# A change to a kernel

A Trainium2 kernel in raw Bass. Each change is traced through the code before it is run; then its result is given, and at the end why.

## The inputs

From the reference program:

~~~python
D_MODEL = 1024
BATCH = 1
SEQ = 256
DEPTH = 2
N_A_LAYERS = DEPTH // 2
N_B_LAYERS = DEPTH - N_A_LAYERS
RMS_EPS = 1e-6
RWKV_HEAD = 64
RWKV_HEADS = D_MODEL // RWKV_HEAD
LORA_DECAY = 64
LORA_AAA = 64
LORA_MV = 32
LORA_GATE = 160
LNX_EPS = 64e-5
ATT_HEAD = 64
HEADS_PER_GROUP = D_MODEL // ATT_HEAD
DILATED_GROUPS = ((128, 1), (512, 4), (2048, 16))
N_GROUPS = len(DILATED_GROUPS)
BLOCK = 128
ROPE_THETA = 10000.0
Q_WIDTH = N_GROUPS * HEADS_PER_GROUP * ATT_HEAD
O_WIDTH = HEADS_PER_GROUP * ATT_HEAD
D_FF = -(-8 * D_MODEL // (3 * 256)) * 256
kernel_name = "yoco_rwkv7_dilated_window_hybrid"
_drawn_inputs = setup_inputs
def setup_inputs(seed: int = 0) -> dict:
    key = jax.random.key(seed)
    ks = iter(jax.random.split(key, 64))
    D, NA, NB = D_MODEL, N_A_LAYERS, N_B_LAYERS
    nrm = lambda shape, scale: jax.random.normal(next(ks), shape, jnp.float32) * scale
    gain = lambda shape: 1.0 + nrm(shape, 0.02)
    return {
        "x": nrm((BATCH, SEQ, D), 1.0),
        "a_norm_g": gain((NA, D)),
        "a_mu": jax.random.uniform(next(ks), (NA, 6, D), jnp.float32),
        "a_w_r": nrm((NA, D, D), D ** -0.5),
        "a_w_k": nrm((NA, D, D), D ** -0.5),
        "a_w_v": nrm((NA, D, D), D ** -0.5),
        "a_w0": jax.random.uniform(next(ks), (NA, D), jnp.float32, -6.5, -1.5),
        "a_w1": nrm((NA, D, LORA_DECAY), D ** -0.5),
        "a_w2": nrm((NA, LORA_DECAY, D), 0.1 * LORA_DECAY ** -0.5),
        "a_a0": nrm((NA, D), 0.1),
        "a_a1": nrm((NA, D, LORA_AAA), D ** -0.5),
        "a_a2": nrm((NA, LORA_AAA, D), 0.5 * LORA_AAA ** -0.5),
        "a_v0": nrm((NA - 1, D), 0.1),
        "a_v1": nrm((NA - 1, D, LORA_MV), D ** -0.5),
        "a_v2": nrm((NA - 1, LORA_MV, D), 0.5 * LORA_MV ** -0.5),
        "a_g1": nrm((NA, D, LORA_GATE), D ** -0.5),
        "a_g2": nrm((NA, LORA_GATE, D), LORA_GATE ** -0.5),
        "a_k_k": 0.85 + nrm((NA, D), 0.05),
        "a_k_a": 1.0 + nrm((NA, D), 0.05),
        "a_r_k": -0.04 + nrm((NA, RWKV_HEADS, RWKV_HEAD), 0.02),
        "a_lnx_g": gain((NA, D)),
        "a_lnx_b": nrm((NA, D), 0.01),
        "a_w_o": nrm((NA, D, D), D ** -0.5),
        "kv_norm_g": gain((D,)),
        "w_kv": nrm((D, 2 * Q_WIDTH), D ** -0.5),
        "k_norm_g": gain((N_GROUPS, ATT_HEAD)),
        "b_norm_g": gain((NB, D)),
        "b_w_q": nrm((NB, D, Q_WIDTH), D ** -0.5),
        "b_q_norm_g": gain((NB, N_GROUPS, ATT_HEAD)),
        "b_w_o": nrm((NB, O_WIDTH, D), O_WIDTH ** -0.5),
        "f_norm_g": gain((DEPTH, D)),
        "f_w_gu": nrm((DEPTH, D, 2 * D_FF), D ** -0.5),
        "f_w_down": nrm((DEPTH, D_FF, D), D_FF ** -0.5),
    }
def setup_inputs(seed=0):
    import zlib
    import numpy as np
    out = dict(_drawn_inputs(seed))
    spreads = {}
    factors = {'a_w1': 8.0,
     'a_w2': 8.0,
     'a_lnx_g': 5.291,
     'a_lnx_b': 8.0,
     'kv_norm_g': 8.0,
     'k_norm_g': 8.0,
     'b_norm_g': 8.0,
     'b_q_norm_g': 8.0,
     'f_norm_g': 2.877}
    for name, (base, spread) in spreads.items():
        noise = np.random.default_rng([zlib.crc32(name.encode()), seed]).standard_normal(out[name].shape)
        drawn = base * np.exp(spread * noise) if base else spread * noise
        out[name] = __import__('jax').numpy.asarray(drawn.astype(out[name].dtype))
    for name, factor in factors.items():
        out[name] = (out[name] * factor).astype(out[name].dtype)
    return out
~~~

## The kernel

This version passes the check below. Parts that the changes do not touch are left out, as marked.

~~~python
import math
import numpy as np
import concourse.bass as bass
from concourse import mybir
from contextlib import ExitStack
F32 = mybir.dt.float32
I32 = mybir.dt.int32
F32R = mybir.dt.float32r
ALU = mybir.AluOpType
ACT = mybir.ActivationFunctionType
AX = mybir.AxisListType
P = 128
D, T = 1024, 256
KT, RT = D // P, T // P
HD = 64
LW, LG = 64, 160
# ... lines 17 to 20 left out
KAPPA = math.exp(-0.5)
# ... lines 22 to 25 left out
ROWS = ["mu0", "mu1", "mu2", "mu3", "mu4", "mu5", "w0", "a0", "k_k", "k_a", "r_k", "lnx_g", "lnx_b", "norm_g"]
NR = len(ROWS)
# ... lines 28 to 64 left out
def program(nc, ins, out):
    ctx = ExitStack()
    with ctx:
# ... lines 68 to 78 left out
        rows = sb("rows", [P, D])
# ... lines 80 to 90 left out
        wmix = raws.enter_context(nc.sbuf_tensor("wmix", [P, 4, KT * 256], F32))
# ... lines 92 to 97 left out
        g2s = sb("g2s", [P, 2, 256])
        gsm = sb("gsm", [P, 64])
# ... lines 100 to 109 left out
        ident, halves = C("ident"), C("halves")
# ... lines 111 to 118 left out
        bank = [ctx.enter_context(nc.psum_tensor(f"bank{i}", [P, 512], F32)) for i in range(3)]
# ... lines 120 to 124 left out
        bank = [b[:, :] for b in bank]
        names = {}
        def S(name):
            if name not in names:
                names[name] = sem(name)
            return names[name]
        cv = Carve()
        hT = cv.take(KT * T, "p (k t) -> p k t", k=KT)
        dT = cv.take(KT * T, "p (k t) -> p k t", k=KT)
# ... lines 134 to 136 left out
        tg = cv.take(2 * T, "p (k t) -> p k t", k=2)
# ... lines 138 to 153 left out
        Gc = cg.take(4 * 129, "p (q t) -> p q t", q=4)
        E1 = cg.take(4 * 129, "p (q t) -> p q t", q=4)
        En = sz.rearrange("p n t -> p (n t)")
# ... lines 157 to 159 left out
        rn = over_X[:, 512:1024]
# ... lines 161 to 178 left out
        on = cg.take(512, "p (c n i) -> p c n i", c=2, n=2)
# ... lines 180 to 237 left out
        UNITS, RAWS = 6, 3
# ... lines 239 to 253 left out
        asm = gsm
        MS, MV, RS = ([asm[:, a:a + 6] for a in at] for at in ((16, 40), (24, 52), (32, 58)))
        wo_v = wmix[:, :, :].rearrange("p a (b n) -> p (a b) n", n=D)
# ... lines 257 to 259 left out
        WO_PIECES = ((0, 0, wo_g[:, :]), (0, 2, wo_r[:, :]), (0, 4, wo_h[:, :]), (0, 5, wo_e[:, :]), (0, 6, hkq[:, 1, 0, 1024:2048]),
                     (1, 0, slot0[:, 0:1024]), (1, 2, slot0[:, 1024:2048]), (1, 4, slot0[:, 2048:3072]), (1, 6, slot1[:, 0:1024]))
        wo_hi = [h.rearrange("p (k n) -> p k n", n=512) for j, k0, h in WO_PIECES]
        def wo_part(i, of):
            j, k0, h = WO_PIECES[i]
            return of[:, k0:k0 + h.shape[1] // 512, j * 512:(j + 1) * 512]
# ... lines 266 to 272 stand in the diff
        s_wm = [S(f"wmix{i}_loaded") for i in range(4)]
        s_l2 = S("lora2_loaded")
        s_gu = [S(f"gate_up{i}_loaded") for i in range(2)]
        s_dn = [S(f"down{i}_loaded") for i in range(2)]
        s_raw = [S(f"projection_weights{i}_loaded") for i in range(RAWS)]
        s_wo, s_qkg, s_out = S("wo_loaded"), S("qk_gains_loaded"), S("stored")
        block = ctx.enter_context(nc.Block())
        @block.sync
        def _(sp):
            for r in range(RT):
# ... lines 283 to 290 stand in the diff
            wo_rows = ins["a_w_o"][0].rearrange("(g n p) d -> g p n d", p=P, n=2)
            def load_second(c0):
                sp.dma_start(wa2[0:LW, :], ins["a_w2"][0][:, bass.ds(c0, 256)]).then_inc(s_l2, 16)
                sp.dma_start(wa2[LW:P, :], ins["a_a2"][0][:, bass.ds(c0, 256)]).then_inc(s_l2, 16)
                sp.dma_start(g2s[:, 0, :], ins["a_g2"][0][0:P, bass.ds(c0, 256)]).then_inc(s_l2, 16)
                sp.dma_start(g2s[0:LG - P, 1, :], ins["a_g2"][0][P:LG, bass.ds(c0, 256)]).then_inc(s_l2, 16)
# ... lines 297 to 303 left out
            sp.dma_start(cst[:, P:NCONST], ins["const"][:, P:NCONST]).then_inc(s_const, 16)
# ... lines 305 to 323 left out
            def load_ffn(layer, f, b, n, first):
# ... lines 325 to 334 left out
                sp.dma_start(raw[b][:, 2048:3072], ins["f_w_down"][layer][bass.ds(f * P, P), :]).then_inc(s_dn[b], 16)
# ... lines 336 to 351 left out
            def load_half(p, u, fresh):
                if not fresh:
                    sp.wait_ge(S("dve_w_lo"), p * UNITS + (u + 1 - RAWS))
                c0 = p * P
                k0 = u % 2 * (KT // 2)
                for g in range(NG):
                    sp.dma_start(rawh[u % RAWS].rearrange("p (k g n) -> p k g n", g=NG, n=P)[:, :, g, :],
                                 srcs[u // 2][:, k0:k0 + KT // 2, g, bass.ds(c0, P)]).then_inc(s_raw[u % RAWS], 16)
            sp.wait_ge(S("dve_gu_lo"), NF)
            sp.wait_ge(S("dve_dn_lo"), NF)
            for u in range(RAWS):
                load_half(0, u, True)
            sp.wait_ge(S("dve_ffn"), 4)
            for w, n in ((0, "k_norm_g"), (1, "b_q_norm_g")):
                src = ins[n] if w == 0 else ins[n][0]
# ... lines 367 to 374 stand in the diff
            load_gain(0, ins["f_norm_g"][1])
            sp.wait_ge(S("dve_w_lo"), KT * UNITS)
            ffn(1)
            for i in range(4):
                r, cols_ = i // 2, slice(i % 2 * 512, (i % 2 + 1) * 512)
# ... lines 380 to 383 left out
        def _(pe):
            def mm(o, a, b, start=True, stop=True):
                return pe.matmul(o, a, b, start=start, stop=stop)
# ... lines 387 to 389 left out
            def turn_rows(src, n0, tiles=range(RT)):
                for r in tiles:
                    pe.wait_ge(S(src[1]), n0 + r + 1)
                    for j in range(2):
                        for q in range(4):
                            k = 4 * j + q
                            m = pe.transpose(bank[2 * r + j][:, q * P:(q + 1) * P], src[0][:, r, k * P:(k + 1) * P], ident)
                        m.then_inc(S("pe_turned"), 1)
            def turn_half_rows(n0, r):
                for j in range(2):
                    pe.wait_ge(S("dve_hn"), n0 + 2 * r + j + 1)
                    for q in range(4):
                        k = 4 * j + q
                        m = pe.transpose(bank[2 * r + j][:, q * P:(q + 1) * P], fhn[:, r, k * P:(k + 1) * P], ident)
                    m.then_inc(S("pe_turned"), 1)
# ... lines 405 to 412 stand in the diff
            for r in range(RT):
                for j in range(2):
                    if r == 0 and j == 0:
# ... lines 416 to 418 left out
                    for q in range(4):
                        k = 4 * j + q
                        m = pe.transpose(bank[2 * r + j][:, q * P:(q + 1) * P], hn[:, r, k * P:(k + 1) * P], ident)
# ... lines 422 to 424 left out
            pe.wait_ge(S("act_turned"), 2)
            pe.wait_ge(S("dve_turned"), 2)
            for k in range(KT):
# ... lines 428 to 430 left out
                if k % 4 == 3:
                    for s_ in range(4):
                        m = mm(bank[3 + s_][32 * s_:32 * s_ + 32, 0:T], g1s[:, k - 3 + s_, P:LG], xs[2][:, k - 3 + s_, :], k == 3, k == KT - 1)
            m.then_inc(S("pe_lora"), 1)
            pe.wait_ge(s_lora, 32)
# ... lines 436 to 438 left out
                mw = mm(bank[0][0:LW, 0:T], w1s[:, k, :], xs[0][:, k, :], k == 0, k == KT - 1)
                ma = mm(bank[1][LW:P, 0:T], a1s[:, k, :], xs[1][:, k, :], k == 0, k == KT - 1)
            mw.then_inc(S("pe_lora"), 1)
# ... lines 442 to 448 stand in the diff
            def project(b, i, src, name, quarters=range(4)):
                for n, k0 in ((v // 2, v % 2 * (KT // 2)) for v in quarters):
                    for k in range(k0, k0 + KT // 2):
# ... lines 452 to 455 left out
            def project_parts(b, i, hi, parts, name, quarters=range(4)):
                w_parts = [v.rearrange("p (k n) -> p k n", k=KT) for v in (hi, mix_lo[:, i, :])]
                for n, k0 in ((v // 2, v % 2 * (KT // 2)) for v in quarters):
                    for k in range(k0, k0 + KT // 2):
# ... lines 460 to 500 left out
            def group(it, behind=True, ahead=True):
# ... lines 502 to 514 left out
                def turn_norms():
                    pe.wait_ge(S("act_rn"), it + 1)
# ... lines 517 to 547 left out
                for c in range(2):
# ... lines 549 to 553 left out
                    for banks, src, read in ((MB, bP, "dve_mats"), (MK, kP, "act_mats")):
                        if c == 1:
                            pe.wait_ge(S(read), it * 4 + 2)
                        for nn in range(2):
                            for h in range(2):
                                hp = slice(h * HD, (h + 1) * HD)
                                m = mm(bank[banks[h]][:, nn * 256:(nn + 1) * 256], src[hp, nn, c * P:(c + 1) * P],
                                       ar[hp, nn, c, :, :].rearrange("p m t -> p (m t)"))
                                if nn == 1:
                                    m.then_inc(S("pe_mats"), 1)
                def values_fill(l):
                    if l == 0:
                        project(6, 2, xv, "pe_v", range(early, 3))
                    elif l == 1:
                        project(6, 2, xv, "pe_v", range(max(early, 3), 4))
                        for j, src in enumerate((kP, bP)):
                            for n in range(2):
                                m = pe.transpose(bank[4][:, (2 * j + n) * P:(2 * j + n + 1) * P], src[:, n, 0:P], ident)
# ... lines 572 to 585 stand in the diff
                        pe.wait_ge(S("act_v"), it + 1)
                        for c in range(2):
                            for n in range(2):
                                m = pe.transpose(bank[6][:, (2 * c + n) * P:(2 * c + n + 1) * P],
                                                 vT[:, n * T + c * P:n * T + (c + 1) * P], ident)
# ... lines 591 to 673 left out
                for n in range(2):
                    mm(bank[6][:, n * P:(n + 1) * P], ar[:, n, 1, 1, :], St[:, n, :], True, False)
                    for h in range(2):
                        u = 2 * n + h
                        hh = slice(h * HD, (h + 1) * HD)
                        o = hcols(bank[6], u)
                        mm(o, M[:, 4 + u, 3, :], Vn[:, 1, n, hh], False, False)
                        m = mm(o, M[:, 4 + u, 1, :], UUs[:, 1, n, hh], False, h == 1)
                m.then_inc(S("pe_o"), 1)
# ... lines 683 to 689 stand in the diff
            project(7, 1, xk, "pe_k", (1, 2, 3))
            pe.wait_ge(s_const, 16)
            group(0, behind=False)
# ... lines 693 to 790 left out
            def heads(p, b):
                def project_half(u, tiles=range(RT)):
                    what, h = u // 2, u % 2
                    src = qparts if what == 1 else kparts
                    pe.wait_ge(S("act_w_hi"), p * UNITS + (u + 1))
                    if b is None and what < 2:
                        pe.wait_ge(S("dve_aturned"), 2 if u == 0 else 4 * what + 4)
# ... lines 798 to 807 left out
                    pe.wait_ge(S("dve_w_lo"), p * UNITS + (u + 1))
# ... lines 809 to 818 left out
                def scores(r):
# ... lines 820 to 823 left out
                    for g in range(NG):
                        keys, at = (slice(0, T), 0) if g == 0 else (slice(r * P, (r + 1) * P), (g + 1) * P)
                        n = keys.stop - keys.start
                        for h in range(2):
                            hp = slice(h * HD, (h + 1) * HD)
# ... lines 829 to 844 left out
                A, B = p is not None, b is not None
# ... lines 846 to 891 left out
        def _(act):
            def A(o, i, f, **k):
                return act.activation(o, i, f, **k)
# ... lines 895 to 903 left out
            def half_squares(stage, r):
                for j in range(2):
# ... lines 906 to 916 left out
                    A(o, x[:, r, cols], ACT.Square, scale=D ** -0.5, accum_out=small[:, 8 + i:9 + i]).then_inc(S("act_hs"), 1)
# ... lines 918 to 920 left out
            A(scratch0[:, 0:512], x[:, 1, 0:512], ACT.Square, scale=D ** -0.5, accum_out=small[:, 1:2]).then_inc(S("act_ss"), 1)
            act.wait_ge(S("pool_rs"), 2)
            A(hn[:, 1, 512:D], x[:, 1, 512:D], ACT.Copy, scale=small[:, 5:6]).then_inc(S("act_hn0"), 1)
            act.wait_ge(S("dve_par"), 1)
            for r in range(RT):
                act.wait_ge(S("pe_turned"), 2 * r + 2)
                for q in range(4):
                    m = A(hT[:, 4 + q, r * P:(r + 1) * P], bank[2 * r + 1][:, q * P:(q + 1) * P], ACT.Copy, scale=par[:, 4 + q, NR - 1:NR])
                m.then_inc(S("act_turned"), 1)
            act.wait_ge(S("pe_lora"), 1)
            A(tg[:, 0, :], bank[2][:, 0:T], ACT.Sigmoid).then_inc(S("act_lora"), 1)
# ... lines 932 to 938 stand in the diff
            A(twa[LW:P, :], bank[1][LW:P, 0:T], ACT.Copy).then_inc(S("act_lora"), 1)
            def pgc(n, name):
                i = ROWS.index(name)
# ... lines 942 to 945 left out
            def group(it, behind=True, ahead=True):
                if behind:
# ... lines 948 to 957 left out
                if not behind:
                    act.wait_ge(S("pe_grest"), 1)
                    A(tg[0:LG - P, 1, :], bank[3][0:LG - P, 0:T], ACT.Sigmoid).then_inc(S("act_lora"), 1)
                    act.wait_ge(S("dve_xk"), 2)
                    A(x_hi[:, 1, :], xk.rearrange("p k t -> p (k t)"), ACT.Copy).then_inc(S("act_x_hi"), 1)
                    act.wait_ge(S("dve_mix"), 1)
                    A(x_hi[:, 0, :], xr.rearrange("p k t -> p (k t)"), ACT.Copy).then_inc(S("act_x_hi"), 1)
                act.wait_ge(S("pe_k"), it + 1)
                for n in range(2):
                    A(kkr[:, n, :], bank[7][:, n * T:(n + 1) * T], ACT.Copy, scale=pgc(n, "k_k"))
                    m = A(sq[:, n, :], bank[7][:, n * T:(n + 1) * T], ACT.Square, scale=pgc(n, "k_k"))
# ... lines 969 to 984 stand in the diff
                        act.wait_ge(S("pe_wo"), it * 4 - 4)
                    A(y_hi[:, :, :], yT[:, :, :], ACT.Copy).then_inc(S("act_y_hi"), 1)
                if not behind:
                    decays()
                if not behind:
                    act.wait_ge(S("pool_zeros"), 2)
                for c in range(2):
                    for h in range(2):
                        act.wait_ge(S("pe_mats"), it * 8 + (4 * c + h + 3))
                        A(M[:, 4 * c + h:4 * c + 4:2, 2:4, :], bank[MK[h]].rearrange("p (u m t) -> p u m t", u=2, m=2), ACT.Copy).then_inc(S("act_mats"), 1)
                if ahead:
                    act.wait_ge(s_wm[1], it * 16 + 32)
                    A(kw_hi, wmix[:, 1, :], ACT.Copy).then_inc(S("act_mix_hi"), 1)
                act.wait_ge(S("pe_v"), it + 1)
                A(vT, bank[6], ACT.Copy).then_inc(S("act_v"), 1)
                act.wait_ge(S("pe_tk"), it + 1)
                A(kPn.rearrange("p n i -> p (n i)"), bank[4][:, 0:256], ACT.Copy)
                A(bPn.rearrange("p n i -> p (n i)"), bank[4][:, 256:512], ACT.Copy).then_inc(S("act_kn"), 1)
                if ahead:
                    act.wait_ge(s_wm[0], it * 16 + 32)
                    A(rw_hi, wmix[:, 0, :], ACT.Copy).then_inc(S("act_mix_hi"), 1)
                if ahead:
# ... lines 1007 to 1009 left out
                    A(ow_hi, wmix[:, 3, :], ACT.Copy).then_inc(S("act_mix_hi"), 1)
                if not ahead:
                    act.wait_ge(s_gu[0], 32)
                    A(wsp[:, 1, 0, 0:2048], raw[0][:, 0:2048], ACT.Copy).then_inc(S("act_gu_hi"), 1)
                    act.wait_ge(s_dn[0], 16)
                    A(wsp[:, 1, 0, 2048:3072], raw[0][:, 2048:3072], ACT.Copy).then_inc(S("act_dn_hi"), 1)
# ... lines 1016 to 1018 left out
                A(gT, bank[5], ACT.Copy).then_inc(S("act_g"), 1)
                act.wait_ge(S("pe_tv"), it + 1)
                A(Vn.rearrange("p c n i -> p (c n i)"), bank[6], ACT.Copy).then_inc(S("act_vn"), 1)
                act.wait_ge(S("pe_z0"), it + 1)
                A(Zs, bank[6][:, 0:256], ACT.Copy).then_inc(S("act_z"), 1)
                lo, up = BLK
                for q in range(2):
                    act.wait_ge(S("pe_T"), it * 2 + q + 1)
                    A(Tc[lo, 4 * q:4 * q + 4, :], bank[4 + q][lo, 0:256].rearrange("p (u t) -> p u t", u=4), ACT.Copy).then_inc(S("act_T"), 1)
                for q in range(2):
                    act.wait_ge(S("pe_U"), it * 12 + 11 + q)
                    A(Us[lo, 4 * q:4 * q + 4, up], bank[2 + q][lo, 0:256].rearrange("p (u t) -> p u t", u=4), ACT.Copy).then_inc(S("act_U"), 1)
                for c in range(2):
                    if c == 1 and not ahead:
                        square_output(NGRP, 0)
                    if c == 1:
                        act.wait_ge(S("pe_z1"), it + 1)
                        A(Zs, bank[4][:, 0:256], ACT.Copy).then_inc(S("act_z"), 1)
                    act.wait_ge(S("pe_uu"), it * 2 + c + 1)
                    A(UUs[:, c, :, :].rearrange("p n i -> p (n i)"), bank[(1, 5)[c]][:, 0:256], ACT.Copy).then_inc(S("act_uu"), 1)
# ... lines 1039 to 1045 left out
            def ffn(layer):
                base = layer * NF
                def gu_hi(f, b, n):
                    act.wait_ge(s_gu[b], n * 32)
                    A(wsp[:, 1 - b, 0, 0:2048], raw[b][:, 0:2048], ACT.Copy).then_inc(S("act_gu_hi"), 1)
                def dn_hi(f, b, n, used=True):
# ... lines 1052 to 1054 left out
                    A(wsp[:, 1 - b, 0, 2048:3072], raw[b][:, 2048:3072], ACT.Copy).then_inc(S("act_dn_hi"), 1)
                def sides(f, b, used=True):
                    for m_ in range(2):
# ... lines 1058 to 1060 left out
                        A(side[:, m_, :], gu_bank(b, m_)[:, T:2 * T], ACT.Copy).then_inc(S("act_side"), 1)
# ... lines 1062 to 1067 left out
                def rows_hi(r):
                    for j in range(2):
                        act.wait_ge(S("pe_turned"), (4, 16)[layer] + 2 * r + j + 1)
                        A(hparts[:, 0, 4 * j:4 * j + 4, r * P:(r + 1) * P],
                          bank[2 * r + j].rearrange("p (q t) -> p q t", q=4), ACT.Copy).then_inc(S("act_hsp"), 1)
# ... lines 1073 to 1106 left out
            def rows_hi(parts, banks, n0):
                for i in range(4):
                    act.wait_ge(S("pe_turned"), n0 + i + 1)
                    r, j = i // 2, i % 2
                    A(by_parity(parts[:, 0], j, r), of_parity(banks[i]), ACT.Copy).then_inc(S("act_aturned"), 1)
            def half_hi(p, u, used=True):
                act.wait_ge(s_raw[u % RAWS], p * (32 * 3) + 16 * NG * (u // RAWS + 1))
                if used:
                    act.wait_ge(S("pe_half"), p * (2 * UNITS) + 2 * (u - 1))
                A(wpj[:, u % 2, 0, :], rawh[u % RAWS], ACT.Copy).then_inc(S("act_w_hi"), 1)
# ... lines 1117 to 1123 left out
            def heads(p, b, follow=True):
                def copy_raw(w, r):
                    act.wait_ge(S("pe_half"), p * (2 * UNITS) + (4 * w + r + 3))
                    A(akr[:, 2 * w + r, :], bank[r][:, 0:384], ACT.Copy).then_inc(S("act_raw"), 1)
                def square(w, r):
                    act.wait_ge(S("act_raw"), p * 4 + (2 * w + r + 1))
                    if b is not None or w or r:
                        act.wait_ge(S("dve_ass"), p * 4 + (2 * w + r))
                    A(asq, akr[:, 2 * w + r, :], ACT.Square).then_inc(S("act_asq"), 1)
# ... lines 1133 to 1137 left out
                def copy_p(r, h):
                    act.wait_ge(S("pe_pT"), b * 4 + (2 * r + h + 1))
                    A(pT[r][:, h, :], SCORES[r][h], ACT.Copy).then_inc(S("act_pT"), 1)
                def copy_qk(w, dst):
                    for r in range(RT):
                        act.wait_ge(S("pe_qkT"), p * 4 + (2 * w + r + 1))
                        A(dst[:, :, r * P:(r + 1) * P], QK[w][r][:, 0:384].rearrange("p (g t) -> p g t", g=3),
                          ACT.Copy).then_inc(S("act_qkT"), 1)
                def copy_v(r):
                    act.wait_ge(S("pe_half"), p * (2 * UNITS) + (r + 11))
                    A(Vs[:, r, :], bank[r][:, 0:384], ACT.Copy).then_inc(S("act_Vs"), 1)
                def copy_o(r):
# ... lines 1150 to 1156 stand in the diff
                X, B = p is not None, b is not None
# ... lines 1158 to 1164 stand in the diff
                if X: copy_raw(1, 0); copy_raw(1, 1); square(1, 0)
                if B: copy_o(0); copy_p(1, 0); copy_p(1, 1)
                if X: half_hi(p, 5); square(1, 1)
                if X and not follow: wo_high(4, last + 8)
                if X and follow: half_hi(p + 1, 0)
                if B: copy_o(1)
                if X and not follow: wo_high(5, last + 10); wo_high(6, last + 10)
                if X: copy_v(0); copy_qk(0, kTt); copy_v(1); copy_qk(1, qTt)
                if X and p in EARLY_PIECES: wo_high(EARLY_PIECES[p])
                if X and follow: half_hi(p + 1, 1)
                if X and not follow: wo_high(7, last + 10); wo_high(8, last + 12)
# ... lines 1176 to 1182 left out
        def _(dve):
# ... lines 1184 to 1188 left out
            class Seq:
# ... lines 1190 to 1195 left out
                def mark(self, m):
                    m.then_inc(chain, 1)
                    if self.it is None:
                        self.n += 1
                    else:
                        self.k += 1
                def sync(self):
                    if self.it is None:
                        dve.wait_ge(chain, self.n)
                    else:
                        dve.wait_ge(chain, self.it * self.per + (self.n + self.k))
# ... lines 1207 to 1211 left out
            def step(m):
                q.mark(m)
                q.sync()
# ... lines 1215 to 1220 stand in the diff
            def mean_row(stage, r):
                dve.wait_ge(S("act_hs"), 4 * stage + 2 * r + 2)
                dve.tensor_scalar(small[:, 2 + r:3 + r], small[:, 8 + 2 * r:9 + 2 * r], small[:, 9 + 2 * r:10 + 2 * r], RMS_EPS,
                                  ALU.add, ALU.add).then_inc(S("dve_ms"), 1)
            def scale_half(stage, r, j, o, gi, count, name):
                dve.wait_ge(s_gain[gi], count)
                dve.wait_ge(S("pool_rs"), (stage + 1) * RT + r + 1)
                cols = slice(j * 512, (j + 1) * 512)
                stt(o[:, r, cols], x[:, r, cols], small[:, 4 + r:5 + r], gain[:, gi, cols], ALU.mult, ALU.mult).then_inc(S(name), 1)
# ... lines 1230 to 1234 left out
            dve.tensor_scalar(small[:, 2:3], small[:, 0:1], 1.0 / D, RMS_EPS, ALU.mult, ALU.add).then_inc(S("dve_ms"), 1)
# ... lines 1236 to 1238 left out
            dve.tensor_scalar(small[:, 3:4], small[:, 1:2], small[:, 8:9], RMS_EPS, ALU.add, ALU.add).then_inc(S("dve_ms"), 1)
            dve.wait_ge(S("pool_rs"), 1)
            dve.tensor_scalar(hn[:, 0, :], x[:, 0, :], small[:, 4:5], None, ALU.mult).then_inc(S("dve_hn0"), 1)
            dve.wait_ge(S("pe_par"), 1)
            dve.tensor_copy(par[:, :, :], bank[7][:, 0:KT * NR].rearrange("p (k n) -> p k n", k=KT)).then_inc(S("dve_par"), 1)
            dve.wait_ge(S("pool_rs"), 2)
            dve.tensor_scalar(hn[:, 1, 0:512], x[:, 1, 0:512], small[:, 5:6], None, ALU.mult).then_inc(S("dve_hn0"), 1)
            dve.wait_ge(S("dve_par"), 1)
            ka = ROWS.index("k_a")
            def group_columns(it):
# ... lines 1249 to 1251 left out
                dve.tensor_copy(pg[:, :, NR:NR + 1].rearrange("p n o -> p (n o)"), omk[:, two]).then_inc(S("dve_pg"), 1)
            for r in range(RT):
                dve.wait_ge(S("pe_turned"), 2 * r + 1)
                for k in range(4):
                    m = dve.tensor_scalar(hT[:, k, r * P:(r + 1) * P], bank[2 * r][:, k * P:(k + 1) * P], par[:, k, NR - 1:NR], None, ALU.mult)
                m.then_inc(S("dve_turned"), 1)
            dve.wait_ge(S("dve_turned"), 2)
            def difference(k0, n):
                ks = slice(k0, k0 + n)
                dve.tensor_scalar(dT[:, ks, 0:1], hT[:, ks, 0:1], -1.0, None, ALU.mult)
                step(tt(dT[:, ks, 1:T], hT[:, ks, 0:T - 1], hT[:, ks, 1:T], ALU.subtract))
            def mix(i, dst, name, k0=0, n=KT):
                for k in range(k0, k0 + n):
                    m = stt(dst[:, k, :], dT[:, k, :], par[:, k, i:i + 1], hT[:, k, :], ALU.mult, ALU.add)
                m.then_inc(S(name), 1)
# ... lines 1267 to 1273 stand in the diff
                mix(4, xs[1], "dve_xs", k0, 2)
            step(dve.tensor_scalar(omk[:, :], par[:, :, ka], -1.0, 1.0, ALU.mult, ALU.add))
            group_columns(0)
            for k0 in (0, KT // 2):
                mix(2, xk, "dve_xk", k0, KT // 2)
# ... lines 1279 to 1281 left out
            dve.wait_ge(s_const, 16)
# ... lines 1283 to 1289 left out
            def low_part(dst, src, hi, done):
                tt(dst, src, hi.bitcast(F32), ALU.subtract).then_inc(S(done), 1)
# ... lines 1292 to 1294 left out
            def norm_output(it, c, meanwhile=None):
# ... lines 1296 to 1303 left out
                tt(occ, o, wide_[0], ALU.subtract).then_inc(S("dve_oc"), 1)
                dve.wait_ge(S("act_osq"), it * 2 + (c - 1))
                step(dve.tensor_reduce(st[3], osq[:, cut].rearrange("p (u i) -> p u i", u=4), AX.X, ALU.add))
                dve.tensor_scalar(st[4], st[3], 1.0 / HD, LNX_EPS, ALU.mult, ALU.add).then_inc(S("dve_var"), 1)
# ... lines 1308 to 1310 left out
                tt(on[:, c, :, :].rearrange("p n (h i) -> p (n h) i", h=2), occ, wide_[1], ALU.mult).then_inc(S("dve_on"), 1)
# ... lines 1312 to 1325 left out
            def group(it, behind=True, ahead=True):
# ... lines 1327 to 1357 left out
                tt(gsm[:, 0:2], g0[:, :, 0, 128], g1[:, :, 1, 64], ALU.add).then_inc(S("dve_G"), 1)
                def guard_squares():
                    dve.wait_ge(S("pe_ss"), it + 1)
                    dve.tensor_scalar(gsm[:, 48:56], bank[3][:, 0:8], 1e-24, None, ALU.max).then_inc(S("dve_ssm"), 1)
                def invert_norms():
                    dve.wait_ge(S("act_nrm"), it + 1)
                    dve.reciprocal(gsm[:, 48:56], gsm[:, 56:64]).then_inc(S("dve_rn"), 1)
                if behind:
                    guard_squares()
                dve.wait_ge(S("act_sa"), it + 1)
                for n in range(2):
                    m = dve.tensor_scalar(t1[:, n, :], sa[:, n, :], pgc(n, "k_a"), pg[:, n, NR:NR + 1], ALU.mult, ALU.add)
                step(m)
                arf = ar.rearrange("p n c m t -> p (n c) m t")
                def receptances():
                    dve.wait_ge(S("pe_r"), it + 1)
# ... lines 1374 to 1382 stand in the diff
                dve.wait_ge(S("act_sq"), it + 1)
                step(tt(flat(kT_), bank[7], flat(t1), ALU.mult))
                lg = ROWS.index("lnx_g")
                def unit_keys():
                    dve.wait_ge(S("pe_rn"), it + 1)
# ... lines 1388 to 1394 stand in the diff
                    q.mark(dve.tensor_copy(pl[:, :, :], par[:, two, lg:lg + 2]))
                    decayed_keys()
                    dve.wait_ge(S("act_y_hi"), it)
# ... lines 1398 to 1400 left out
                else:
                    guard_squares()
                    invert_norms()
                    dve.wait_ge(S("act_x_hi"), 1)
                    dve.wait_ge(S("pe_k"), 1)
# ... lines 1406 to 1411 stand in the diff
                q.sync()
                tt(flat(bP), bb, En, ALU.mult).then_inc(S("dve_scaled"), 1)
                if not behind:
                    q.mark(dve.tensor_copy(pl[:, :, :], par[:, two, lg:lg + 2]))
                    low_half("xk", 1)
                if behind:
# ... lines 1418 to 1421 left out
                if not behind:
# ... lines 1423 to 1442 left out
                for l in range(1, LEVELS - 1):
                    for h in range(2):
                        us = slice(4 * h, 4 * h + 4)
                        dve.wait_ge(S("pe_X"), it * 12 + 2 * l + h - 1)
                        tt(Xc[:, us, :], bank[h][:, 0:256].rearrange("p (u t) -> p u t", u=4),
                           levels[:, l:l + 1, :].broadcast_to([P, 4, HD]), ALU.mult).then_inc(S("dve_X"), 1)
# ... lines 1449 to 1496 left out
            def half_lo(p, u):
                dve.wait_ge(S("act_w_hi"), p * UNITS + (u + 1))
                low_part(wpj[:, u % 2, 1, :], rawh[u % RAWS], wpj[:, u % 2, 0, :], "dve_w_lo")
# ... lines 1500 to 1568 left out
            def rows_lo(parts, banks, n0, tiles):
                for i in tiles:
# ... lines 1571 to 1573 left out
                    low_part(part[1], of_parity(banks[i]), part[0], "dve_aturned")
# ... lines 1575 to 1581 left out
            half_lo(0, 0)
            rows_lo(kparts, KEY_BANKS, 0, (1, 3))
            scale_rows(ahn2, 1, 32, 0, "dve_ahn")
            half_lo(0, 1)
# ... lines 1586 to 1592 stand in the diff
                    dve.wait_ge(S("act_asq"), p * 4 + (j + 1))
                    dve.tensor_reduce(MS[j % 2], asq.rearrange("p (g d) -> p g d", g=6), AX.X, ALU.add).then_inc(S("dve_ass"), 1)
                    dve.wait_ge(S("dve_ass"), p * 4 + (j + 1))
# ... lines 1596 to 1601 stand in the diff
                       rs, ALU.mult).then_inc(S("dve_kn"), 1)
                    dve.wait_ge(S("dve_kn"), p * 4 + (j + 1))
                    cosb = rot[:, w, 0, r, :, :].rearrange("p g (o d) -> p g o d", o=1).broadcast_to([P, NG, 2, HD])
                    q.mark(tt(am1[:, :, :, :], akn[:, :, :, :], cosb, ALU.mult))
                    for c, d in ((0, 32), (32, 0)):
                        sinb = rot[:, w, 1, r, :, c:c + 32].rearrange("p g (o d) -> p g o d", o=1).broadcast_to([P, NG, 2, 32])
                        m = tt(am2[:, :, :, c:c + 32], akn[:, :, :, d:d + 32], sinb, ALU.mult)
                    step(m)
                    tt(akr[:, j, :], am1.rearrange("p g h d -> p (g h d)"), am2.rearrange("p g h d -> p (g h d)"), ALU.add).then_inc(S("dve_kr"), 1)
                def mask_max(r, h):
# ... lines 1612 to 1617 left out
                    dve.tensor_scalar(asm[:, 4 + i:5 + i], asm[:, i:i + 1], -SCALE, None, ALU.mult).then_inc(S("dve_nm"), 1)
                def normalise(r):
# ... lines 1620 to 1622 left out
                    for h in range(2):
                        i = 2 * r + h
                        dve.tensor_scalar(pr[r][:, h, :], pr[r][:, h, :], asm[:, 12 + i:13 + i], None, ALU.mult).then_inc(S("dve_pn"), 1)
# ... lines 1626 to 1629 left out
                def wo_low(i):
                    dve.wait_ge(S("act_wo_hi"), i + 1)
                    low_part(wo_part(i, wmix_low), wo_part(i, wo_v), wo_hi[i], "dve_wo_lo")
                X, B = p is not None, b is not None
                if B: mask_max(0, 0); mask_max(0, 1)
                if X and B: half_lo(p, 2)
                if not X: wo_low(5)
                if B: normalise(0)
                if B: mask_max(1, 0); mask_max(1, 1)
                if X: mean_squares(0, 0); half_lo(p, 3)
                if X: mean_squares(0, 1)
# ... lines 1641 to 1648 stand in the diff
                if X and follow: half_lo(p + 1, 1)
                if X and p in EARLY_PIECES: wo_low(EARLY_PIECES[p])
                if X and not follow: wo_low(4)
# ... lines 1652 to 1658 left out
        def _(pool):
            pool.wait_ge(S("dve_mhalf"), 1)
            def root(dst, src, n):
                return pool.tensor_tensor(dst, src, mhalf[:, 0:n], ALU.pow)
            def norm_root(n):
                for r in range(RT):
# ... lines 1665 to 1670 stand in the diff
            pool.wait_ge(S("pool_zeros"), 1)
            pool.memset(Us[HD:P, :, 0:HD], 0.0).then_inc(S("pool_zeros"), 1)
            pool.wait_ge(S("pool_zeros"), 2)
            eye2 = C("eye2").rearrange("p (o t) -> p o t", o=1).broadcast_to([P, 8, HD])
            pool.wait_ge(s_const, 16)
            pool.tensor_copy(Uc, eye2).then_inc(S("pool_eye"), 1)
            for it in range(NGRP):
                for h in range(2):
                    us = slice(4 * h, 4 * h + 4)
# ... lines 1680 to 1684 left out
                for c in range(2):
                    pool.wait_ge(S("dve_var"), it * 2 + (c + 1))
                    root(gsm[:, 40 + 4 * c:44 + 4 * c], gsm[:, 32 + 4 * c:36 + 4 * c], 4).then_inc(S("pool_ors"), 1)
# ... lines 1688 to 1694 stand in the diff
                    pool.tensor_tensor(rot[:, w, 0, r, :, :], qkg[:, w, :, :], cosr.broadcast_to([P, NG, HD]), ALU.mult).then_inc(S("pool_rot"), 1)
# ... lines 1696 to 1705 stand in the diff
       "b_norm_g", "b_w_q", "b_q_norm_g", "b_w_o", "f_norm_g", "f_w_gu", "f_w_down"]
def kernel(**inputs):
    import concourse.bacc as bacc
# ... lines 1709 to 1712 left out
    rows = np.concatenate([np.asarray(inputs[n]).reshape(-1, D) for n in ROW_INPUTS], 0)
    for name in INS + ["const", "rows"]:
        a = {"const": table, "rows": rows}.get(name)
        if a is None:
# ... lines 1717 to 1723 left out
~~~

## The check

Each version is built for the chip and then run in the instruction-level simulator with its race detector on. The run must end, and the outputs must be finite and agree with the reference within bounds. A version can fail by a data race, a semaphore race, a deadlock, NaN or inf, wrong values, a read of memory that it has not written, or a refusal by the build. The simulator fills memory that was never written with NaN and refuses most reads of bytes that still belong to an earlier tile. The race detector takes semaphore waits and drains, with what follows from them, as order. Queue order serves between TensorE's matmuls and transposes, except in the row-tile case below; on another engine it does not order a compute instruction's write after an earlier compute instruction's read, whatever the distance. It also counts as data races, when nothing orders them, two engines on one PSUM bank and 32-partition quadrant, reads included; two matmuls from different row tiles of one tiling mode into one bank and quadrant; and two Pool instructions in which different Q7 cores both read or both write the same 16 partitions, the cores being counted from each operand's start partition. A wait on an engine's compute instruction covers its earlier compute instructions. Most reads of SBUF or PSUM bytes last written under another tensor's name are refused, padding included.

## Change 1, to the kernel above

~~~diff
--- before.py
+++ after.py
@@ -266,7 +266,7 @@
         def wo_at(j, k):
             i = next(i for i, (j_, k0, h) in enumerate(WO_PIECES) if j_ == j and k0 <= k < k0 + h.shape[1] // 512)
             return i, wo_hi[i][:, k - WO_PIECES[i][1], :]
-        s_ident, s_const, s_rows, s_lora = S("ident_loaded"), S("const_loaded"), S("rows_loaded"), S("lora_loaded")
+        s_ident_rows, s_const, s_lora = S("ident_rows_loaded"), S("const_loaded"), S("lora_loaded")
         s_lora_g = S("lora_g_loaded")
         s_x = [S(f"x{r}_loaded") for r in range(RT)]
         s_gain = [S("gain0_loaded"), S("gain1_loaded")]
@@ -283,8 +283,8 @@
                 sp.dma_start(x[:, r, :], ins["x"][0][r * P:(r + 1) * P, :]).then_inc(s_x[r], 16)
             def load_gain(i, src):
                 sp.dma_start(gain[:, i, :], src.partition_broadcast(P)).then_inc(s_gain[i], 16)
-            sp.dma_start(ident, ins["const"][:, 0:P]).then_inc(s_ident, 16)
-            sp.dma_start(rows[0:NR, :], ins["rows"]).then_inc(s_rows, 16)
+            sp.dma_start(ident, ins["const"][:, 0:P]).then_inc(s_ident_rows, 16)
+            sp.dma_start(rows[0:NR, :], ins["rows"]).then_inc(s_ident_rows, 16)
             for dst, n, loaded in ((g1s, "a_g1", s_lora_g), (w1s, "a_w1", s_lora), (a1s, "a_a1", s_lora)):
                 sp.dma_start(dst, ins[n][0].rearrange("(k p) n -> p k n", p=P)).then_inc(loaded, 16)
             cols = [ins[n][0].rearrange("(k p) n -> p k n", p=P) for n in ("a_w_r", "a_w_k", "a_w_v")]
@@ -367,8 +367,12 @@
                 sp.dma_start(qkg[:, w], src.partition_broadcast(P)).then_inc(s_qkg, 16)
             for u in range(RAWS, UNITS):
                 load_half(0, u, False)
-            sp.dma_start(wo_v, ins["b_w_o"][0].rearrange("(k p) d -> p k d", p=P)).then_inc(s_wo, 16)
-            with sp.Fori(1, KT) as p:
+            wo_blocks = ins["b_w_o"][0].rearrange("(k p) d -> p k d", p=P)
+            for u in range(UNITS):
+                load_half(1, u, False)
+                for k in ((0,), (1,), (2,), (3,), (4, 5), (6, 7))[u]:
+                    sp.dma_start(wo_v[:, k, :], wo_blocks[:, k, :]).then_inc(s_wo, 16)
+            with sp.Fori(2, KT) as p:
                 for u in range(UNITS):
                     load_half(p, u, False)
             sp.wait_ge(S("dve_ahn"), 3 * RT)
@@ -405,8 +409,7 @@
             pe.wait_ge(S("dve_ones"), 1)
             for _ in range(18):
                 mm(bank[4][:, 0:P], onec[:, :], onec[:, :])
-            pe.wait_ge(s_ident, 16)
-            pe.wait_ge(s_rows, 16)
+            pe.wait_ge(s_ident_rows, 32)
             for k in range(KT):
                 m = pe.transpose(bank[7][:, k * NR:(k + 1) * NR], rows[0:NR, k * P:(k + 1) * P], ident[0:NR, 0:NR])
             m.then_inc(S("pe_par"), 1)
@@ -442,7 +445,7 @@
             ma.then_inc(S("pe_lora"), 1)
             def join_gate():
                 pe.wait_ge(s_const, 16)
-                pe.wait_ge(S("act_gparts"), 1)
+                pe.wait_ge(S("act_lora"), 2)
                 for c in range(2):
                     m = mm(bank[3][0:LG - P, 0:T], C("eye2")[:, 32 * c:32 * c + 32], tg[:, 1, :], c == 0, c == 1)
                 m.then_inc(S("pe_grest"), 1)
@@ -572,14 +575,14 @@
                         m.then_inc(S("pe_tk"), 1)
                     elif l in (2, 3):
                         n = l - 2
-                        pe.wait_ge(S("act_lora"), 4)
+                        pe.wait_ge(S("act_lora"), 5)
                         if n == 0:
                             pe.wait_ge(S("dve_rkr"), it + 1)
                             if behind:
                                 pe.wait_ge(S("dve_xadd"), it * 4)
                             mm(bank[7], halves, rkr.rearrange("p n t -> p (n t)")).then_inc(S("pe_bonus"), 1)
                         mm(bank[5][:, n * T:(n + 1) * T], g2s[:, 0, n * P:(n + 1) * P], tg[:, 0, :], True, False)
-                        m = mm(bank[5][:, n * T:(n + 1) * T], g2s[0:LG - P, 1, n * P:(n + 1) * P], tg[0:LG - P, 1, :], False, True)
+                        m = mm(bank[5][:, n * T:(n + 1) * T], g2s[:, 1, n * P:(n + 1) * P], tg[:, 1, :], False, True)
                         if n == 1:
                             m.then_inc(S("pe_g"), 1)
                     elif l == 4:
@@ -683,7 +686,7 @@
             pe.wait_ge(s_wm[1], 16)
             pe.wait_ge(S("dve_xk"), 1)
             project(7, 1, xk, "pe_k", [0])
-            pe.wait_ge(S("act_lora"), 3)
+            pe.wait_ge(S("act_lora"), 4)
             second_rank(0)
             join_gate()
             pe.wait_ge(S("dve_xk"), 2)
@@ -932,7 +935,7 @@
             for s_ in range(4):
                 part = slice(32 * s_, 32 * s_ + 32)
                 m = A(tg[part, 1, :], bank[3 + s_][part, 0:T], ACT.Copy)
-            m.then_inc(S("act_gparts"), 1)
+            m.then_inc(S("act_lora"), 1)
             act.wait_ge(S("pe_lora"), 2)
             A(twa[0:LW, :], bank[0][0:LW, 0:T], ACT.Tanh).then_inc(S("act_lora"), 1)
             act.wait_ge(S("pe_lora"), 3)
@@ -969,16 +972,21 @@
                 m.then_inc(S("act_sq"), 1)
                 def decays():
                     act.wait_ge(S("dve_G"), it + 1)
+                    A(En.rearrange("p (q t) -> p q t", q=4), Gc[:, :, 1:129], ACT.Exp, scale=KAPPA).then_inc(S("act_E"), 1)
+                    if behind:
+                        spread_norms()
                     A(E1[:, :, :], Gc[:, :, :], ACT.Exp, scale=-KAPPA).then_inc(S("act_E"), 1)
-                    A(En.rearrange("p (q t) -> p q t", q=4), Gc[:, :, 1:129], ACT.Exp, scale=KAPPA).then_inc(S("act_E"), 1)
                     A(gsm[:, 2:4], gsm[:, 0:2], ACT.Exp, scale=-KAPPA).then_inc(S("act_E"), 1)
+                def spread_norms():
+                    act.wait_ge(S("dve_rn"), it + 1)
+                    A(rn.rearrange("p (u i) -> p u i", u=8), gsm[:, 48:56].rearrange("p (u o) -> p u o", o=1).broadcast_to([P, 8, HD]),
+                      ACT.Copy).then_inc(S("act_rn"), 1)
                 act.wait_ge(S("dve_ssm"), it + 1)
                 A(gsm[:, 56:64], gsm[:, 48:56], ACT.Sqrt).then_inc(S("act_nrm"), 1)
                 if behind:
                     decays()
-                act.wait_ge(S("dve_rn"), it + 1)
-                A(rn.rearrange("p (u i) -> p u i", u=8), gsm[:, 48:56].rearrange("p (u o) -> p u o", o=1).broadcast_to([P, 8, HD]),
-                  ACT.Copy).then_inc(S("act_rn"), 1)
+                else:
+                    spread_norms()
                 if behind:
                     act.wait_ge(S("dve_y"), it)
                     if it > 1:
@@ -1150,7 +1158,7 @@
                     act.wait_ge(S("pe_o2"), b * 2 + (r + 1))
                     A(oT[:, b, :].rearrange("p (i c) -> p c i", c=2)[:, r, :], OUT[r], ACT.Copy).then_inc(S("act_oT"), 1)
                 def wo_high(i, freed=None):
-                    act.wait_ge(s_wo, 16)
+                    act.wait_ge(s_wo, 16 * KT)
                     if freed:
                         act.wait_ge(S("pe_half"), freed)
                     A(wo_hi[i], wo_part(i, wo_v), ACT.Copy).then_inc(S("act_wo_hi"), 1)
@@ -1158,7 +1166,9 @@
                 last = 2 * UNITS * (KT - 1)
                 if X and B: half_hi(p, 2)
                 if B: probs(0, 0); probs(0, 1)
-                if X: copy_raw(0, 0); copy_raw(0, 1); half_hi(p, 3); square(0, 0); square(0, 1)
+                if X: copy_raw(0, 0); copy_raw(0, 1)
+                if X and not B: square(0, 0); half_hi(p, 3); square(0, 1)
+                if X and B: half_hi(p, 3); square(0, 0); square(0, 1)
                 if B: probs(1, 0); probs(1, 1)
                 if X: half_hi(p, 4)
                 if B: copy_p(0, 0); copy_p(0, 1)
@@ -1215,6 +1225,8 @@
             dve.memset(onec[:, :], 1.0).then_inc(S("dve_ones"), 1)
             dve.wait_ge(S("dve_ones"), 1)
             dve.memset(mhalf[:, :], -0.5).then_inc(S("dve_mhalf"), 1)
+            for hp in (slice(LG - P, HD), slice(HD, P)):
+                q.mark(dve.memset(g2s[hp, 1, :], 0.0))
             def scale_rows(o, gi, count, r, name):
                 dve.wait_ge(s_gain[gi], count)
                 stt(o[:, r, :], x[:, r, :], small[:, 4 + r:5 + r], gain[:, gi, :], ALU.mult, ALU.mult).then_inc(S(name), 1)
@@ -1267,7 +1279,9 @@
             for k0, n in ((0, 2), (2, 2), (4, 4)):
                 if k0 == 4:
                     dve.wait_ge(S("act_turned"), 2)
-                difference(k0, n)
+                    dve.wait_ge(S("pool_diff"), 2)
+                else:
+                    difference(k0, n)
                 mix(5, xs[2], "dve_xs", k0, n)
             for k0 in range(0, KT, 2):
                 mix(1, xs[0], "dve_xs", k0, 2)
@@ -1374,9 +1388,14 @@
                     for n in range(2):
                         m = stt(rkr[:, n, :], bank[4][:, n * T:(n + 1) * T], pgc(n, "r_k"), kT_[:, n, :], ALU.mult, ALU.mult)
                     m.then_inc(S("dve_rkr"), 1)
+                    dve.wait_ge(S("act_E"), it * 3 + 3)
                     tt(arf[:, :, 1, :], v4(bank[4]), E1[:, :, 1:129], ALU.mult)
                 if not behind:
                     mix(3, xv, "dve_mix")
+                    dve.wait_ge(S("pe_grest"), 1)
+                    for hp in (slice(LG - P, HD), slice(HD, P)):
+                        q.mark(dve.memset(tg[hp, 1, :], 0.0))
+                    q.sync()
                 else:
                     invert_norms()
                 dve.wait_ge(S("pe_k"), it + 1)
@@ -1388,7 +1407,7 @@
                     step(tt(kn, flat(kkr), bank[3], ALU.mult))
                     q.mark(tt(bb, kn, flat(sa), ALU.mult))
                 def decayed_keys():
-                    dve.wait_ge(S("act_E"), it * 3 + 3)
+                    dve.wait_ge(S("act_E"), it * 3 + 1)
                     tt(v4(flat(kP)), v4(flat(kT_)), v4(En), ALU.mult)
                 if behind:
                     gate_output(it)
@@ -1406,6 +1425,8 @@
                     low_half("xk", 0)
                     unit_keys()
                     decayed_keys()
+                if not behind:
+                    dve.wait_ge(S("act_E"), 3)
                 stt(arf[:, :, 0, :], v4(kn), -1.0, E1[:, :, 0:128], ALU.mult, ALU.mult)
                 if not behind:
                     receptances()
@@ -1586,7 +1607,6 @@
             scale_rows(ahn2, 1, 32, 1, "dve_ahn")
             rows_lo(qparts, QUERY_BANKS, 4, (0, 1, 2, 3))
             half_lo(0, 2)
-            dve.wait_ge(S("pool_rot"), 12)
             def heads(p, b, follow=True):
                 def mean_squares(w, r):
                     j = 2 * w + r
@@ -1596,6 +1616,8 @@
                     dve.tensor_scalar(MV[j % 2], MS[j % 2], 1.0 / HD, RMS_EPS, ALU.mult, ALU.add).then_inc(S("dve_av"), 1)
                 def norm_rotate(w, r):
                     j = 2 * w + r
+                    if b is None and r == 0:
+                        dve.wait_ge(S("pool_rot"), 6 * w + 6)
                     dve.wait_ge(S("pool_ars"), p * 4 + (j + 1))
                     rs = RS[j % 2].rearrange("p (g o) -> p g o", o=1).broadcast_to([P, 6, HD])
                     tt(akn.rearrange("p g h d -> p (g h) d"), akr[:, j, :].rearrange("p (g d) -> p g d", g=6),
@@ -1641,8 +1663,9 @@
                 if not X: wo_low(6)
                 if B: normalise(1)
                 if not X: wo_low(7); wo_low(8); out_lo(0); out_lo(1)
-                if X: half_lo(p, 4)
-                if X: norm_rotate(0, 0); norm_rotate(0, 1); mean_squares(1, 0); half_lo(p, 5)
+                if X and B: half_lo(p, 4); norm_rotate(0, 0)
+                if X and not B: norm_rotate(0, 0); half_lo(p, 4)
+                if X: norm_rotate(0, 1); mean_squares(1, 0); half_lo(p, 5)
                 if X: mean_squares(1, 1); norm_rotate(1, 0); norm_rotate(1, 1)
                 if X and follow: half_lo(p + 1, 0)
                 if X and B: out_lo(0); out_lo(1)
@@ -1665,6 +1688,10 @@
                     pool.wait_ge(S("dve_ms"), n * RT + r + 1)
                     root(small[:, 4 + r:5 + r], small[:, 2 + r:3 + r], 1).then_inc(S("pool_rs"), 1)
             norm_root(0)
+            pool.wait_ge(S("act_turned"), 2)
+            upper = slice(KT // 2, KT)
+            pool.tensor_scalar(dT[:, upper, 0:1], hT[:, upper, 0:1], -1.0, None, ALU.mult).then_inc(S("pool_diff"), 1)
+            pool.tensor_tensor(dT[:, upper, 1:T], hT[:, upper, 0:T - 1], hT[:, upper, 1:T], ALU.subtract).then_inc(S("pool_diff"), 1)
             pool.wait_ge(S("dve_mix"), 2)
             pool.memset(work[:, 0:8 * 512], 0.0).then_inc(S("pool_zeros"), 1)
             pool.wait_ge(S("pe_lora"), 3)
@@ -1688,7 +1715,7 @@
             norm_root(1)
             norm_root(2)
             pool.wait_ge(s_qkg, 32)
-            for w in range(2):
+            def tables(w):
                 for r in range(RT):
                     cosr = C("cos")[:, r * HD:(r + 1) * HD].rearrange("p (o d) -> p o d", o=1)
                     sinr = C("sin")[:, r * HD:(r + 1) * HD].rearrange("p (o d) -> p o d", o=1)
@@ -1696,10 +1723,19 @@
                     for a, b in ((0, 32), (32, 0)):
                         pool.tensor_tensor(rot[:, w, 1, r, :, a:a + 32], qkg[:, w, :, b:b + 32],
                                            sinr[:, :, a:a + 32].broadcast_to([P, NG, 32]), ALU.mult).then_inc(S("pool_rot"), 1)
-            with pool.Fori(0, KT) as p:
+            def mean_root(p, j):
+                pool.wait_ge(S("dve_av"), p * 4 + j + 1)
+                root(RS[j % 2], MV[j % 2], 6).then_inc(S("pool_ars"), 1)
+            pool.wait_ge(S("dve_aturned"), 8)
+            tables(0)
+            mean_root(0, 0)
+            mean_root(0, 1)
+            tables(1)
+            mean_root(0, 2)
+            mean_root(0, 3)
+            with pool.Fori(1, KT) as p:
                 for j in range(4):
-                    pool.wait_ge(S("dve_av"), p * 4 + j + 1)
-                    root(RS[j % 2], MV[j % 2], 6).then_inc(S("pool_ars"), 1)
+                    mean_root(p, j)
             norm_root(3)
 ROW_INPUTS = ["a_mu", "a_w0", "a_a0", "a_k_k", "a_k_a", "a_r_k", "a_lnx_g", "a_lnx_b", "a_norm_g"]
 INS = ["x", "a_w_r", "a_w_k", "a_w_v", "a_w1", "a_w2", "a_a1", "a_a2", "a_g1", "a_g2", "a_w_o", "kv_norm_g", "w_kv", "k_norm_g",
~~~

### Trace

1. The diff, in order:
 - `s_ident` and `s_rows` merge into `s_ident_rows`, with PE waiting for 32.
 - The `b_w_o` load into `wo_v` (wmix) becomes eight DMAs on `s_wo` between the p=1 `load_half` calls. `Fori` starts at 2.
 - `act_gparts` becomes an `act_lora` increment, and the waits shift to 2, 4 and 5.
 - The second gate matmul uses all 128 rows of `g2s[:, 1]` and `tg[:, 1]`, with DVE memsets on rows 32:128 of both.
 - ACT computes En first, then (behind) `rn`, then E1. The DVE `act_E` waits change.
 - `wo_high` waits for `16 * KT`.
 - ACT and DVE orders in `heads` change when b is None.
 - `difference(4, 4)` moves to Pool with `pool_diff`.
 - The `pool_rot` wait is split into 6 and 12. Pool tables interleave with `mean_root`, and Pool's `Fori` starts at 1.

2. Merged load semaphore. Two DMAs add 16 each, and PE waits `s_ident_rows, 32`. The Trainium skill's DMA page warns that partial sums of two DMAs sharing a semaphore prove nothing. Here the wait is for the full total, so both have landed. Closed.

3. `s_wo` count. The tuples `(0,), (1,), (2,), (3,), (4, 5), (6, 7)` name eight blocks, so the total is 128 = `16 * KT`. `wo_v[:, k, :]` is [128, 1024], as is `wo_blocks[:, k, :]`. Wmix holds 4*8*256 = 8192 floats, which is eight blocks of 1024. Every block is written later than the old single DMA, so a write-after-read that was ordered before remains ordered.

4. Can SP and ACT deadlock over `s_wo`? `load_half(1, 0)` waits `dve_w_lo` 6+1-3 = 4. `load_half(1, 5)` waits 9, which is `half_lo(1, 2)`. That comes near the head of heads(1, 0), after ACT's `half_hi(p, 2)` there. A `wo_high` at the end of heads(1, ..) is behind both, and at p=7 the count is long complete. Only a key 0 in `EARLY_PIECES` would make ACT wait in heads(0) for its own later work. That dictionary is in omitted lines, so nothing printed shows the cycle. SP's `Fori(2, KT)` begins with wait 12+0-2 = 10, continuing the same sequence.

5. `act_lora` values. ACT increments in order: `tg[:, 0]` gives 1, the four part copies 2, Tanh on twa 3, the twa copy 4, and the sigmoid of `tg[0:32, 1]` in group 0 gives 5. `join_gate` needs the parts: 2. `second_rank(0)` needs twa: 4. The gate product needs the last sigmoid: 5. All increments come from one FIFO engine. Consistent.

6. Gate matmul operands. Who writes `g2s[32:128, 1, :]`? The DVE memsets on 32:64 and 64:128 at the program start do. The DMA writes `g2s[0:LG - P, 1, :]`, rows 0:32, disjoint from them. PE sees the memsets through later DVE waits such as `dve_rkr`. For `tg[32:128, 1]`, the old partial sums were read by `join_gate`. DVE waits `pe_grest` 1 and then memsets, so that read is over. ACT's sigmoid writes rows 0:32 only. PE's product waits `dve_rkr` 1, and in group 0 `receptances()` runs after the memsets. Added rows contribute 0 times 0. The partition starts 32 (count 32) and 64 (count 64) stay within ordinary quadrants.

7. Does DVE's new `pe_grest` wait hang? PE reaches `join_gate` after `dve_xk` 1, `act_lora` 4 and `s_const`. DVE produced `dve_xk` before group 0, and the ACT values depend on earlier work. PE's `dve_xk` 2 follows `join_gate` and is already supplied. No cycle. The marks before the groups advance `q.n` through `mark`. Within group 0 they are counted by whichever mode the omitted `Seq` lines set. The printed `mark`/`sync` pair counts each added mark once. Whether `per` needs group 0 to match the others stands in omitted lines. Group 0's printed body already differs from the others.

8. Decay order. Now `act_E` is it*3+1 for En, +2 for E1 and +3 for the gsm exponent. `decayed_keys` reads En only and waits +1. `receptances` waits +3 before reading E1. `stt(arf[:, :, 0, :] ... E1 ...)` in group 0 has `act_E` 3. What about a later group, say it=2? The printed line `dve.wait_ge(S("act_y_hi"), it)` waits for 2. ACT's y_hi number 2 is issued in group 2 after `decays()`, so by completion it covers E1 and gsm of group 2. This is ordered even if the omitted lines hold no `receptances()`.

9. Deadlock in `decays`? Behind: ACT waits `dve_G`, emits En, then waits `dve_rn` it+1. DVE makes `dve_rn` in `invert_norms()` straight after t1, needing `act_nrm`, which ACT issued before `decays`, and `act_sa`, whose write is in omitted lines but which the old order also needed before `dve_rn`. No E1 is needed before it. In group 0 `spread_norms()` runs before `decays()`, and DVE's `invert_norms()` precedes `decayed_keys()`. `spread_norms` is defined before either call executes. The E1 overwrite still follows `dve_G` of the same group, after all DVE reads of the former E1.

10. Pool difference. ACT writes `hT[:, 4 + q, ...]` for both r, and `act_turned` 2 covers k 4..7 and all 256 columns. Pool reads exactly `upper` = 4:8. Its two writes are columns 0:1 and 1:T of dT, disjoint. DVE waits `pool_diff` 2 before `mix(5, xs[2], ..., 4, 4)`, and every later mix is behind that wait. Can Pool's zero memset of `work` race its own dT writes? Pool waits `dve_mix` 2, and DVE reached that after `pool_diff` 2, so the chain closes. Partition starts are all 0, so core ownership matches. Operands are SBUF, legal for Pool. `act_turned` 2 needs `pool_rs` from `norm_root(0)`, which is earlier on Pool.

11. Tables. Each r gives one cosine and two sine increments, so w=0 ends at 6 and w=1 at 12. `6 * w + 6` matches. Pool waits `dve_aturned` 8: four key and four query pieces, all before heads, the same 8 that PE waits for as `4 * what + 4`. Those need only `norm_root(1)` and `norm_root(2)`, which precede. Pool then does root 0 (`dve_av` 1), root 1 (2), tables(1), root 2 (3) and root 3 (4). DVE runs `mean_squares(0, 0)` and `(0, 1)`, then `norm_rotate(0, 0)` waiting `pool_rot` 6 and `pool_ars` 1. Root 2 rewrites RS[0] after `dve_av` 3, which follows `norm_rotate(0, 0)`. `norm_rotate(1, 0)` waits 12 and `pool_ars` 3. In p=1 Pool waits 5..8. Whether rot or qkg shares bytes with a heads buffer is in omitted lines.

12. Reordered heads(0, None). ACT: copy_raw twice (`pe_half` 4), square(0,0), half_hi(0,3) needing `pe_half` 2*(3-1) = 4, then square(0,1) needing `dve_ass` 1. DVE gives that in `mean_squares(0, 0)` after `act_asq` 1. DVE's `half_lo(0, 3)` follows with hi 3 issued before square(0,1). `norm_rotate(0, 0)` before `half_lo(0, 4)` needs only Pool. PE's wait for `dve_w_lo` 5 is delayed, not circular.

13. Weighing: no printed line gives a fault. The riskiest new access is the E1 read with the shortened `act_E` wait. It is closed by `act_E` 3 in group 0 and by `act_y_hi` with `receptances` later. Residual risk lies in the omitted `EARLY_PIECES`, `Seq` mode and aliasing of rot. The forecast is a pass.

Verdict before the run: it passes the check (chance of passing: 84 in 100).

### Result

The version passed the check. It also gave the right result on a Trainium2 chip.

## Why change 1 passed

A near version failed with a data race:

~~~text
RaceCondition: Serialization hazard (Pool instruction with Q7 core 0 writing SBUF partitions 32-47 then Pool instruction with Q7 core 2 writing SBUF partitions 32-47): the earlier instruction is Pool instruction #5 and engine Pool is only synchronized with Pool instructions through #4 when the current instruction issues; two Q7 cores both reading, or both writing, the same 16 SBUF partitions at the same time can corrupt data and hang the Pool engine (seen on trn2 hardware). Make the Pool engine wait for the earlier instruction's completion before it issues the current one.
Earlier instruction:
[cut]
~~~

From that version to this one:

~~~diff
--- before.py
+++ after.py
@@ -583,6 +583,4 @@
                             mm(bank[7], halves, rkr.rearrange("p n t -> p (n t)")).then_inc(S("pe_bonus"), 1)
                         mm(bank[5][:, n * T:(n + 1) * T], g2s[:, 0, n * P:(n + 1) * P], tg[:, 0, :], True, False)
-                        if n == 0 and it == 0:
-                            pe.wait_ge(S("pool_rest"), 4)
                         m = mm(bank[5][:, n * T:(n + 1) * T], g2s[:, 1, n * P:(n + 1) * P], tg[:, 1, :], False, True)
                         if n == 1:
@@ -1228,4 +1226,6 @@
             dve.wait_ge(S("dve_ones"), 1)
             dve.memset(mhalf[:, :], -0.5).then_inc(S("dve_mhalf"), 1)
+            for hp in (slice(LG - P, HD), slice(HD, P)):
+                q.mark(dve.memset(g2s[hp, 1, :], 0.0))
             def scale_rows(o, gi, count, r, name):
                 dve.wait_ge(s_gain[gi], count)
@@ -1393,4 +1393,8 @@
                 if not behind:
                     mix(3, xv, "dve_mix")
+                    dve.wait_ge(S("pe_grest"), 1)
+                    for hp in (slice(LG - P, HD), slice(HD, P)):
+                        q.mark(dve.memset(tg[hp, 1, :], 0.0))
+                    q.sync()
                 else:
                     invert_norms()
@@ -1684,6 +1688,4 @@
                     pool.wait_ge(S("dve_ms"), n * RT + r + 1)
                     root(small[:, 4 + r:5 + r], small[:, 2 + r:3 + r], 1).then_inc(S("pool_rs"), 1)
-            for hp in (slice(32, 64), slice(64, P)):
-                pool.memset(g2s[hp, 1, :], 0.0).then_inc(S("pool_rest"), 1)
             norm_root(0)
             pool.wait_ge(S("act_turned"), 2)
@@ -1691,7 +1693,4 @@
             pool.tensor_scalar(dT[:, upper, 0:1], hT[:, upper, 0:1], -1.0, None, ALU.mult).then_inc(S("pool_diff"), 1)
             pool.tensor_tensor(dT[:, upper, 1:T], hT[:, upper, 0:T - 1], hT[:, upper, 1:T], ALU.subtract).then_inc(S("pool_diff"), 1)
-            pool.wait_ge(S("pe_grest"), 1)
-            for hp in (slice(32, 64), slice(64, P)):
-                pool.memset(tg[hp, 1, :], 0.0).then_inc(S("pool_rest"), 1)
             pool.wait_ge(S("dve_mix"), 2)
             pool.memset(work[:, 0:8 * 512], 0.0).then_inc(S("pool_zeros"), 1)
~~~

The easiest break is in zeroing rows 32 to 127 of `g2s[:, 1]` and `tg[:, 1]`, which the widened gate matmul now reads.

The near version did this on Pool with `pool.memset(g2s[hp, 1, :], 0.0)` and `pool.memset(tg[hp, 1, :], 0.0)`, where `hp` is 32:64, then 64:P. By the check's rule, Q7 cores are counted from each operand's start partition. At start 32, core 0 writes 32-47. In an instruction starting at partition 0, core 2 writes them.

The message names those cores and partitions, but not the tiles. The pair is likely the first `g2s` memset and the `root` in `norm_root(0)`. That root waits only for `dve_ms`, not for `pool_rest`. The `tg` memset before `pool.memset(work[:, 0:8 * 512], 0.0)` has the same shape.

In this version both clears are `dve.memset`, so no Q7 core takes part. The added Pool `dT` instructions start at partition 0. The older `Us[HD:P, :, 0:HD]` memset has `pool_zeros` waits before and after it.

On DVE, `dve.wait_ge(S("pe_grest"), 1)` puts the `tg` clear after the read in `join_gate`. The following `q.sync()` precedes the `dve_rkr` increment that PE awaits.

The trace in hindsight. The forecast was right. 

Step 6 decided the gate operands: who writes rows 32:128 and what orders them. It did not ask why DVE rather than Pool does the clearing. Step 10 asked the Q7 question for the added Pool instructions ("Partition starts are all 0"). Step 13 ranked the E1 read riskiest, whereas the near version broke at the memsets.

Steps 4, 7 and 11 left `EARLY_PIECES`, the `Seq` mode and aliasing of `rot` open in omitted lines. The pass settles them for the simulator, and the correct chip result shows no harm in that run. Step 9's "after all DVE reads of the former E1" also rests partly on omitted lines.

To carry over. When a change clears part of a tile from a non-zero start partition, check the engine: on Pool, recount the Q7 cores from each operand's start and look for a completion wait between that instruction and neighbours with another start.
